# A change to a kernel

A Trainium2 kernel in Tile. Each change is traced through the code before it is run; then its result is given, and at the end why.

## The inputs

From the reference program:

~~~python
D_MODEL = 1024
BATCH = 1
SEQ = 1024
DEPTH = 1
D_MIX = D_MODEL
D_RWKV = D_MIX // 2
D_CONV = D_MIX - D_RWKV
HEAD_DIM = 64
N_RWKV_HEADS = D_RWKV // HEAD_DIM
N_CONV_GROUPS = D_CONV // HEAD_DIM
W_LORA = 32
A_LORA = 32
V_LORA = 32
G_LORA = 96
CONV_WIDTH = 31
FFN_CONV_WIDTH = 3
D_FF = 2816
GLU_COLS = 2 * D_CONV
RWKV_COLS = 3 * D_RWKV + W_LORA + A_LORA + G_LORA
COLS_FIRST = GLU_COLS + RWKV_COLS
COLS_REST = COLS_FIRST + V_LORA
RMS_EPS = 1e-6
LN_EPS = 1e-5
GN_EPS = 64e-5
kernel_name = "rwkv7_conformer_hymba_convffn_trunk"
_drawn_inputs = setup_inputs
def setup_inputs(seed: int = 0) -> dict:
    key = jax.random.key(seed)
    ks = iter(jax.random.split(key, 40))
    f32 = jnp.float32
    def nrm(shape, scale):
        return jax.random.normal(next(ks), shape, f32) * scale
    def unif(shape, lo, hi):
        return jax.random.uniform(next(ks), shape, f32, lo, hi)
    L, Lr = DEPTH, DEPTH - 1
    return {
        "x": nrm((BATCH, SEQ, D_MODEL), 1.0),
        "w_in_first": nrm((D_MODEL, COLS_FIRST), D_MODEL ** -0.5),
        "mu_first": unif((RWKV_COLS,), 0.0, 1.0),
        "w_in_rest": nrm((Lr, D_MODEL, COLS_REST), D_MODEL ** -0.5),
        "mu_rest": unif((Lr, RWKV_COLS + V_LORA), 0.0, 1.0),
        "vres_v0": nrm((Lr, D_RWKV), 0.5),
        "vres_up": nrm((Lr, V_LORA, D_RWKV), 0.1),
        "decay_w0": unif((L, D_RWKV), -6.0, 1.0),
        "decay_up": nrm((L, W_LORA, D_RWKV), 0.1),
        "iclr_a0": nrm((L, D_RWKV), 0.5),
        "iclr_up": nrm((L, A_LORA, D_RWKV), 0.1),
        "gate_up": nrm((L, G_LORA, D_RWKV), G_LORA ** -0.5),
        "k_k": 0.85 + nrm((L, D_RWKV), 0.05),
        "k_a": 1.0 + nrm((L, D_RWKV), 0.05),
        "r_k": nrm((L, N_RWKV_HEADS, HEAD_DIM), 0.1),
        "lnx_g": 1.0 + nrm((L, D_RWKV), 0.05),
        "lnx_b": nrm((L, D_RWKV), 0.01),
        "cconv_w": nrm((L, CONV_WIDTH, D_CONV), CONV_WIDTH ** -0.5),
        "cconv_b": nrm((L, D_CONV), 0.01),
        "cln_g": 1.0 + nrm((L, D_CONV), 0.05),
        "cln_b": nrm((L, D_CONV), 0.01),
        "w_out": nrm((L, D_MIX, D_MODEL), D_MIX ** -0.5),
        "norm_pre_mix": 1.0 + nrm((L, D_MODEL), 0.05),
        "norm_post_mix": 1.0 + nrm((L, D_MODEL), 0.05),
        "norm_pre_ffn": 1.0 + nrm((L, D_MODEL), 0.05),
        "norm_post_ffn": 1.0 + nrm((L, D_MODEL), 0.05),
        "ffn_up": nrm((L, D_MODEL, 2 * D_FF), D_MODEL ** -0.5),
        "ffn_conv_w": nrm((L, FFN_CONV_WIDTH, 2 * D_FF), FFN_CONV_WIDTH ** -0.5),
        "ffn_conv_b": nrm((L, 2 * D_FF), 0.01),
        "ffn_down": nrm((L, D_FF, D_MODEL), D_FF ** -0.5),
    }
def setup_inputs(seed=0):
    import zlib
    import numpy as np
    out = dict(_drawn_inputs(seed))
    spreads = {}
    factors = {'decay_up': 3.732, 'lnx_b': 8.0, 'cconv_b': 4.803, 'cln_b': 8.0, 'ffn_conv_b': 7.022}
    for name, (base, spread) in spreads.items():
        noise = np.random.default_rng([zlib.crc32(name.encode()), seed]).standard_normal(out[name].shape)
        drawn = base * np.exp(spread * noise) if base else spread * noise
        out[name] = __import__('jax').numpy.asarray(drawn.astype(out[name].dtype))
    for name, factor in factors.items():
        out[name] = (out[name] * factor).astype(out[name].dtype)
    return out
~~~

## The kernel

This version passes the check below. Parts that the changes do not touch are left out, as marked.

~~~python
import math
from contextlib import ExitStack, contextmanager
from itertools import cycle
from types import SimpleNamespace
import numpy as np
import concourse.bacc as bacc
import concourse.bass as bass
import concourse.mybir as mybir
import concourse.tile as tile
from concourse.bass_utils import run_bass_kernel_spmd
F32 = mybir.dt.float32
F32R = mybir.dt.float32r
BF16 = mybir.dt.bfloat16
AF = mybir.ActivationFunctionType
ALU = mybir.AluOpType
AX = mybir.AxisListType
PSUM = bass.MemoryType.PSUM
DRAM = bass.MemoryType.DRAM
P = 128
SEQ = 1024
D = 1024
KT = D // P
HALF = 512
QUARTER = 256
CH = 64
NCH = QUARTER // CH
NH = 8
D_RWKV = 512
D_CONV = 512
W_LORA = 32
# ... lines 31 to 36 stand in the diff
GLU = 2 * D_CONV
RMS_EPS = 1e-6
LN_EPS = 1e-5
# ... lines 40 to 46 stand in the diff
PLAIN = FT - JOINT
RAW, MORE_RAW, PAIRS, MORE_PAIRS = 3, 2, 2, 1
PRIO = {"first": -1000, "top": 100000, "rwkv": 1000, "norm": 200000, "conv": 300000, "proj": 400000}
# ... lines 50 to 57 stand in the diff
_o = 0
for _n, _c in PARAMS:
    POFF[_n] = _o
    _o += _c
NPAR = _o
CONSTS = [("ident", 128), ("blk", 128), ("mask", 65), ("scan", 256)]
COFF = {}
_o = 0
for _n, _c in CONSTS:
    COFF[_n] = (_o, _o + _c)
    _o += _c
NCONST = _o
def constants():
    c = np.zeros((P, NCONST), np.float32)
    def put(name, v):
        c[:, COFF[name][0]:COFF[name][1]] = v
    i = np.arange(P)
    put("ident", np.eye(P))
    put("blk", (i[:, None] // 64) == (i[None, :] // 64))
# ... lines 77 to 82 stand in the diff
        self.at = dict(PRIO)
        self.n = 0
        self.low_pool = True
        once = [None]
        self.start = None
        self.homes = {"wr": cycle(once), "wh": cycle(once), "wl": cycle(once)}
    def nm(self, s):
        self.n += 1
        return f"{s}_{self.n}"
    @contextmanager
    def stream(self, name):
        old, self.tc.cur_priority = self.tc.cur_priority, self.at[name]
        yield
        self.at[name], self.tc.cur_priority = self.tc.cur_priority, old
    def bank(self, tag="pb"):
        return self.psum.tile([P, 512], F32, tag=tag, bufs=self.banks[tag], name=self.nm(tag))
    def tl(self, tag, shape, dt=F32):
        return self.mix.tile(shape, dt, tag=tag, bufs=BUFS[tag], name=self.nm(tag))
    def par(self, name, j, n=P):
        c = POFF[name] + j
        return self.params[:n, c:c + 1]
    def con(self, name):
        return self.const[:, COFF[name][0]:COFF[name][1]]
    def mm(self, out, lhsT, rhs, start=True, stop=True, skip=False):
        return self.nc.tensor.matmul(out, lhsT, rhs, start=start, stop=stop, skip_group_check=skip)
    def after(self, i, first):
        self.tc.add_manual_dep(
            i.ins, first.ins.name,
            mybir.DependencyInfo(mybir.DependencyClass.NoSync, mybir.DependencyReason.DATA),
            reason="the bank's first matmul clears it")
    def chain(self, ins):
        for a, b in zip(ins, ins[1:]):
            self.after(b, a)
# ... lines 116 to 125 stand in the diff
    def wtile(self, tag, shape, dt=F32):
        pool = next(self.homes[tag]) or self.wp
        bufs = {self.wp: (RAW, PAIRS), self.wq: (MORE_RAW, MORE_PAIRS)}[pool][tag != "wr"]
        return pool.tile(shape, dt, tag=tag, bufs=bufs, name=self.nm(tag))
    def weight(self, src, shape, home=None, held=None, kept=None):
        with self.tc.high_priority():
            raw = (self.f2p.tile(shape, F32, tag="f2", name=self.nm("wr")) if held is self.hp else
                   self.wtile("wr", shape))
            with ExitStack() as gate:
                if self.start is not None:
                    gate.enter_context(self.tc.issue_after(self.start.ins))
                self.load = self.nc.sync.dma_start(raw, src)
            if held:
                hi, lo = self.pair("w", held)
            elif home:
                hi, lo = (home[0].tile(shape, F32R, tag=t, bufs=BUFS[t], name=self.nm("wm")) for t in home[1:])
            else:
                hi, lo = (self.wtile(t, shape, F32R) for t in ("wh", "wl"))
            if kept and kept[0]:
                self.nc.scalar.copy(hi, raw)
                self.nc.sync.dma_start(lo.bitcast(F32), kept[1])
            else:
                self.low = self.split(hi, lo, raw, self.low_pool)[1]
        if kept and not kept[0]:
            self.nc.sync.dma_start(kept[1], lo.bitcast(F32))
        return hi, lo
    def setup(self):
        nc, tc, ctx, a = self.nc, self.tc, self.ctx, self.a
        pool = lambda name, **kw: ctx.enter_context(tc.tile_pool(name=name, bufs=1, **kw))
        self.cp = pool("const")
        self.small = ctx.enter_context(tc.tile_pool(name="small", bufs=4))
        self.wp = ctx.enter_context(tc.tile_pool(name="wp", bufs=1))
        self.wq = ctx.enter_context(tc.tile_pool(name="wq", bufs=1))
        self.hp = ctx.enter_context(tc.tile_pool(name="hp", bufs=2 * KT))
        self.dp = pool("dram", space=DRAM)
        self.rowp = pool("rowp")
        self.psum = pool("psum", space=PSUM)
        cp = self.cp
        self.params = cp.tile([P, NPAR], F32, name="params")
        self.const = cp.tile([P, NCONST], F32, name="const")
        with self.stream("first"):
            nc.sync.dma_start(self.const[:, :P], a["consts"][:, :P])
        nc.sync.dma_start(self.params, a["params"])
        nc.sync.dma_start(self.const[:, P:], a["consts"][:, P:])
        self.mhalf = cp.tile([P, 8], F32, name="mhalf")
        nc.gpsimd.memset(self.mhalf, -0.5)
        self.mixd = self.dp.tile([SEQ, D], F32, name="mixd")
        self.early = self.dp.tile([EARLY, P, HALF], F32, name="early")
        self.x1d = self.dp.tile([SEQ, D], F32, name="x1d")
        self.ssq = cp.tile([P, 8, 4], F32, name="ssq")
        self.lows = self.dp.tile([22, 2, P, 4, P], F32, name="lows")
        self.sums = self.dp.tile([4, HT, P, 512], F32, name="sums")
        self.plain = self.dp.tile([PLAIN, P, HALF], F32, name="plain")
        self.usums = self.dp.tile([4, P, 512], F32, name="usums")
        self.ecarry = cp.tile([P, 2, 12, 2], F32, name="ecarry")
    def setup_mixer(self, ctx):
        nc, tc, a = self.nc, self.tc, self.a
        pool = lambda name, bufs=1: ctx.enter_context(tc.tile_pool(name=name, bufs=bufs))
        cp = pool("mconst")
        self.mix = pool("mix")
        self.banks = {"pb": 2, "pc": 1, "pe": 2}
        self.xs = [self.psum.tile([P, 512], F32, name=f"xs{g}") for g in range(2)]
        self.wa = cp.tile([P, HALF], F32, name="wa")
        self.dw = cp.tile([P, 16 + 1024], F32, name="dw")
        nc.gpsimd.memset(self.dw[0:64, 528:1040], 0.0)
        self.Y = self.psum.tile([P, 512], F32, name="Y")
        self.lora = cp.tile([G_LORA, D_RWKV], F32, name="lora")
        nc.sync.dma_start(self.lora, a["lora"][:G_LORA, 2])
        self.lw = cp.tile([96, 2, D_RWKV], F32R, name="lw")
        for e in range(2):
            raw = self.wtile("wr", [P, D_RWKV])
            nc.sync.dma_start(raw, a["lora"][:, e])
            nc.scalar.copy(self.lw[:, e], raw[0:96])
            low = self.lw[64:96, e]
            nc.gpsimd.tensor_tensor(low, raw[64:96], low.bitcast(F32), ALU.subtract)
        self.lx = cp.tile([96, 2, QUARTER], F32R, name="lx")
        n = POFF["k_k"]
        self.omu = cp.tile([P, n], F32, name="omu")
        nc.vector.tensor_scalar(self.omu, self.params[:, :n], -1.0, 1.0, ALU.mult, ALU.add)
        self.hw0 = cp.tile([P, 8], F32, name="hw0")
        nc.vector.tensor_scalar(self.hw0, self.params[:, POFF["w0"]:POFF["w0"] + 8], 0.5, None, ALU.mult)
        self.ka = cp.tile([P, 8], F32, name="ka")
# ... lines 208 to 217 stand in the diff
        per = 512 // n
        for b, k0 in enumerate(range(0, KT, per)):
            ps = self.bank(tags[b % len(tags)])
            for i in range(per):
                k = k0 + i
                for t, row in enumerate(rows):
                    o = (k % 4) * P
                    out, src = ps[:, i * n + t * P:i * n + (t + 1) * P], row[k // 4][:, o:o + P]
                    if diags is None:
                        self.transpose(out, src)
                    else:
                        self.mm(out, src, diags[t])
            parts = [(self.par(gname, k0 + i), ps[:, i * n:(i + 1) * n], *hs[k0 + i]) for i in range(per)]
            for g, pv, hi, lo in parts:
                self.mark_hi = nc.scalar.activation(hi[:, toks], pv, AF.Copy, scale=g)
            for g, pv, hi, lo in parts:
                self.mark_lo = nc.vector.scalar_tensor_tensor(lo[:, toks], pv, g, hi[:, toks].bitcast(F32), ALU.mult, ALU.subtract)
    def pair(self, what, pool):
        return tuple(pool.tile([P, HALF], F32R, tag="h", name=self.nm(what)) for _ in range(2))
    def pairs(self, what, pool=None):
        return [self.pair(what, pool or self.hp) for _ in range(KT)]
    def load_rows(self, h, rows):
        for t, row in enumerate(rows):
            rs = slice(h * HALF + t * P, h * HALF + (t + 1) * P)
            for j in range(2):
                self.nc.sync.dma_start(row[j], self.a["x"][rs, j * 512:(j + 1) * 512])
    def norm_rows(self, rows):
        nc = self.nc
        for t, row in enumerate(rows):
            ss = self.small.tile([P, 4], F32, tag="ss", name=self.nm("ss"))
            if t % 2:
                bs = self.small.tile([P, 4, 6], F32, tag="gn", bufs=3, name=self.nm("bs"))[:, 0:2]
                for j in range(2):
                    nc.vector.bn_stats(bs[:, j], row[j])
                nc.vector.bn_aggr(ss[:, 0:2], bs)
                nc.vector.scalar_tensor_tensor(ss[:, 2:3], ss[:, 0:1], ss[:, 0:1], ss[:, 1:2], ALU.mult, ALU.add)
            else:
                for j in range(2):
                    junk = self.tl("pt", [P, 512])
                    nc.scalar.activation(junk, row[j], AF.Square, accum_out=ss[:, j:j + 1])
                nc.vector.tensor_tensor(ss[:, 2:3], ss[:, 0:1], ss[:, 1:2], ALU.add)
            self.rstd(ss[:, 3:4], ss[:, 2:3], 1.0 if t % 2 else 1.0 / D, RMS_EPS)
            nc.scalar.activation(row[0], row[0], AF.Copy, scale=ss[:, 3:4])
            nc.vector.tensor_scalar(row[1], row[1], ss[:, 3:4], None, ALU.mult)
    def project(self, src, m, hs, halves=False, kept=None):
        ps = self.bank()
        low = lambda j: kept and (kept[0], self.lows[kept[1], j, :, :, :m])
        if halves:
            ws = [self.weight(src[j], [P, 4, m], kept=low(j)) for j in range(2)]
            for ts in (slice(0, 256), slice(256, 512)):
                for k in range(KT):
                    (wh, wl), (hi, lo) = ws[k // 4], hs[k]
                    self.mm(ps[:m, ts], wh[:, k % 4], hi[:, ts], start=k == 0, stop=False)
                    self.mm(ps[:m, ts], wh[:, k % 4], lo[:, ts], start=False, stop=False)
                    self.mm(ps[:m, ts], wl[:, k % 4], hi[:, ts], start=False, stop=k == KT - 1)
            return ps
        for j in range(2):
            wh, wl = self.weight(src[j], [P, 4, m], kept=low(j))
            for kk in range(4):
                hi, lo = hs[4 * j + kk]
                first, last = j == 0 and kk == 0, j == 1 and kk == 3
                self.mm(ps[:m], wh[:, kk], hi, start=first, stop=False)
                self.mm(ps[:m], wh[:, kk], lo, start=False, stop=False)
                self.mm(ps[:m], wl[:, kk], hi, start=False, stop=last)
        return ps
    def shift(self, ps, out, mu, h, n=P):
        nc = self.nc
        m = self.params[:n, mu:mu + 1]
        with self.tc.high_priority():
            nc.scalar.activation(out, ps[:n], AF.Copy, scale=self.omu[:n, mu:mu + 1])
            if h == 1:
                nc.vector.scalar_tensor_tensor(
                    out[:, 0:1], self.carry[:n, mu:mu + 1], m, out[:, 0:1], ALU.mult, ALU.add)
            else:
                nc.vector.tensor_copy(self.carry[:n, mu:mu + 1], ps[:n, HALF - 1:HALF])
            nc.vector.scalar_tensor_tensor(
                out[:, 1:], ps[:n, :HALF - 1], m, out[:, 1:], ALU.mult, ALU.add)
    def wa_in(self, h, hs, st):
        nc = self.nc
        ps = self.project(self.a["w_wa"], 64, hs, kept=(h, 21))
        wa = self.wa[0:64]
        self.shift(ps, wa, POFF["mu_wa"], h, 64)
        nc.scalar.activation(wa[:W_LORA], wa[:W_LORA], AF.Tanh)
        st["wa"] = wa
    def gate_in(self, h, hs, st):
        nc = self.nc
        ps = self.project(self.a["w_g"], G_LORA, hs, kept=(h, 20))
        g = self.tl("gd", [G_LORA, HALF])
        self.shift(ps, g, POFF["mu_g"], h, G_LORA)
        nc.scalar.activation(g, g, AF.Tanh, scale=0.5)
        nc.vector.tensor_scalar(g, g, 0.5, 0.5, ALU.mult, ALU.add)
        st["g"] = g
    def rkv_in(self, h, hs, st, name):
        name, pp = name
        j = "rkv".index(name)
        if name == "v":
            t = self.tl("v", [P, 2, HALF])
        else:
            t = self.row("row", 4).rearrange("p (l t) -> p l t", l=2)
        for l in range(2):
            i = 4 * j + 2 * pp + l
            ps = self.project(self.a["w_in"][i], P, hs, h == 0 and name == "k" and pp == l == 0, (h, i))
            self.shift(ps, t[:, l], POFF["mu_r"] + i, h)
        st[name, pp] = t
    def glu_in(self, h, hs, st, i):
        nc, a = self.nc, self.a
        ps2 = self.project(a["w_in"][16 + i], P, hs, kept=(h, 16 + i))
        c = self.tl("c", [P, CONV_W - 1 + HALF])
        with self.tc.high_priority():
            nc.scalar.activation(c[:, CONV_W - 1:], ps2, AF.Tanh, scale=0.5)
        ps1 = self.project(a["w_in"][12 + i], P, hs, kept=(h, 12 + i))
        if h == 0:
            nc.gpsimd.memset(c[:, :CONV_W - 1], 0.0)
        else:
            nc.gpsimd.tensor_copy(c[:, :CONV_W - 1], self.ccarry[:, i])
        with self.tc.high_priority():
            if h == 0 and i == 3:
                t = self.tl("t2", [P, HALF])
                nc.scalar.copy(t, ps1)
                ps1 = t
            nc.vector.scalar_tensor_tensor(c[:, CONV_W - 1:], c[:, CONV_W - 1:], 1.0, ps1, ALU.add, ALU.mult)
# ... lines 339 to 374 stand in the diff
        tok = slice(off, off + QUARTER)
        w3 = lambda t: t.rearrange("p l (c t) -> p l c t", c=NCH)
        flat = lambda t: t.rearrange("p l t -> p (l t)")
        temp = lambda: self.tl("pt", [P, 2, QUARTER])
        halves = [slice(l * QUARTER, (l + 1) * QUARTER) for l in range(2)]
        w.GE = self.small.tile([P, NCH, NH], F32, tag="GE", bufs=2, name=self.nm("GE"))
        w.AR, w.BK = (self.tl("l8", [P, 4, NCH, 2, CH]) for _ in range(2))
        kk4 = self.tl("kk", [P, 4, QUARTER])
        for e in range(2):
            x, hi, lo = st["wa"][32 * e:32 * e + 32, tok], slice(32 * e, 32 * e + 32), slice(32 - 32 * e, 64 - 32 * e)
            nc.scalar.copy(self.lx[hi, e], x)
            nc.scalar.copy(self.lx[64:96, e], x)
            nc.vector.tensor_tensor(self.lx[lo, e], x, self.lx[hi, e].bitcast(F32), ALU.subtract)
        for pp in range(2):
            k, kk = st["k", pp][:, :, tok], kk4[:, 2 * pp:2 * pp + 2]
            ss = self.bank("pe")
            for l in range(2):
                nc.scalar.activation(kk[:, l], k[:, l], AF.Square, scale=self.par("k_k", 2 * pp + l))
            self.mm(ss, self.con("blk"), flat(kk))
            nc.vector.tensor_scalar(flat(kk), ss, 1e-24, None, ALU.max)
            yield
        nc.scalar.activation(kk4, kk4, AF.Ln)
        nc.scalar.activation(kk4, kk4, AF.Exp, scale=-0.5)
        for pp in range(2):
            r, k = (st[n, pp][:, :, tok] for n in "rk")
            ar, bk = w.AR[:, 2 * pp:2 * pp + 2], w.BK[:, 2 * pp:2 * pp + 2]
            kk, sg, aa, e = kk4[:, 2 * pp:2 * pp + 2], temp(), temp(), temp()
            wf, av = self.bank("pe"), self.bank("pe")
            for l in range(2):
                p = 2 * pp + l
                cs = slice(p * P, (p + 1) * P)
                so = halves[l]
                self.mm(wf[:, so], self.lw[:, 0, cs], self.lx[:, 0])
                self.mm(av[:, so], self.lw[:, 1, cs], self.lx[:, 1])
                nc.scalar.activation(sg[:, l], wf[:, so], AF.Tanh, bias=self.hw0[:, p:p + 1], scale=0.5)
                nc.scalar.activation(aa[:, l], av[:, so], AF.Tanh, bias=self.hw0[:, 4 + p:5 + p], scale=0.5)
            yield
            nc.vector.tensor_scalar(flat(sg), flat(sg), 1.0, None, ALU.add)
            for l in range(2):
                nc.vector.tensor_tensor_scan(sg[:, l], self.con("scan"), sg[:, l], 0.0, ALU.mult, ALU.add)
                nc.vector.scalar_tensor_tensor(kk[:, l], k[:, l], self.par("k_k", 2 * pp + l), kk[:, l],
                                               ALU.mult, ALU.mult)
            nc.scalar.activation(e, sg, AF.Exp, scale=-0.5 * DECAY)
            nc.scalar.activation(sg, sg, AF.Exp, scale=0.5 * DECAY)
            nc.vector.tensor_tensor(ar[:, :, :, 0, 1:], w3(kk)[:, :, :, 1:], w3(e)[:, :, :, :CH - 1], ALU.mult)
            nc.gpsimd.tensor_copy(ar[:, :, :, 0, 0:1], w3(kk)[:, :, :, 0:1])
            nc.vector.tensor_tensor(ar[:, :, :, 1, :], w3(r), w3(e), ALU.mult)
            yield
            gd = self.small.tile([P, 2 * NCH], F32, tag="gd", bufs=4, name=self.nm("gd"))
            last = w3(e)[:, :, :, CH - 1]
            nc.scalar.copy(gd.rearrange("p (l c) -> p l c", l=2), last)
            for hd in range(2):
                nc.scalar.copy(w.GE[64:128, :, 4 * pp + hd:4 * pp + hd + 3:2],
                               last[64 * hd:64 * hd + 64].rearrange("p l c -> p c l"))
            nc.vector.scalar_tensor_tensor(flat(kk), flat(aa), 1.0, flat(kk), ALU.add, ALU.mult)
            nc.vector.scalar_tensor_tensor(bk[:, :, :, 1, :], w3(kk), -0.5, w3(sg), ALU.mult, ALU.mult)
            for l in range(2):
                p = 2 * pp + l
                nc.scalar.activation(aa[:, l], aa[:, l], AF.Identity,
                                     bias=self.ka[:, 4 + p:5 + p], scale=self.ka[:, p:p + 1])
            nc.vector.tensor_tensor(aa, aa, k, ALU.mult)
            nc.vector.tensor_tensor(bk[:, :, :, 0, :], w3(aa), w3(sg), ALU.mult)
            for l in range(2):
                nc.vector.scalar_tensor_tensor(aa[:, l], r[:, l], self.par("r_k", 2 * pp + l), aa[:, l],
                                               ALU.mult, ALU.mult)
            w.GD.append(gd)
            w.bon.append(aa)
            yield
    def scores(self, w, j):
        nc = self.nc
        AR, BK = w.AR, w.BK
        if j == 0:
            w.L = self.tl("l8", [P, NCH * NH, CH])
        Lq = w.L
        mask = lambda o: self.con("mask")[:, o:o + CH].unsqueeze(1).broadcast_to([P, 4, CH])
        for c in (2 * j, 2 * j + 1):
            CA = self.tl("ca", [P, NH, CH])
            w.CA.append(CA)
            two = [self.bank("pe") for _ in range(2)]
            part = lambda t, hd, p: t[64 * hd:64 * hd + 64, p, c].rearrange("p a t -> p (a t)")
            self.chain([self.mm(two[hd][:, p * P:(p + 1) * P], part(BK, hd, p), part(AR, hd, p))
                        for p in range(4) for hd in range(2)])
            for hd in range(2):
                pv = two[hd].rearrange("p (u a t) -> p u a t", u=4, a=2)
                us = slice(c * NH + hd, (c + 1) * NH, 2)
                nc.vector.tensor_tensor(Lq[:, us], pv[:, :, 0], mask(0), ALU.mult)
                nc.vector.tensor_tensor(CA[:, hd::2], pv[:, :, 1], mask(1), ALU.mult)
    def keys(self, w):
# ... lines 463 to 467 left out
        for c in range(NCH):
            ps = self.bank("pe")
            for p in range(4):
                self.transpose(ps[:, p * P:(p + 1) * P], w.BK[:, p, c].rearrange("p a t -> p (a t)"))
            CK = self.tl("ck", [P, NH, CH])
            w.CK.append(CK)
            nc.scalar.copy(CK, ps.rearrange("p (h t) -> p h t", h=NH))
        w.RT = RT = self.tl("l8", [P, NCH * NH, CH])
        rv = RT.rearrange("p (c q d) t -> p d q c t", c=NCH, q=4)
        for hd in range(2):
            for l in range(2):
                ls = slice(2 * l, 2 * l + 2)
                nc.scalar.copy(rv[64:128, hd, ls], w.AR[64 * hd:64 * hd + 64, ls, :, 1])
    def bonus(self, w):
        nc = self.nc
        for pp in range(2):
            bo = self.bank("pe")
            b = w.bon[pp]
            self.mm(bo, self.con("blk"), b.rearrange("p l t -> p (l t)"))
            nc.vector.tensor_tensor(b, bo.rearrange("p (l t) -> p l t", l=2),
                                    w.st["v", pp][:, :, w.off:w.off + QUARTER], ALU.mult)
    def inverses(self, w):
        nc = self.nc
        Lq = w.L
        nc.scalar.copy(Lq[96:128, :, 0:32], Lq[96:128, :, 32:64])
# ... lines 493 to 499 left out
        for j in range(1, 15):
            n = 15 - j
            tmp = self.small.tile([P, 56], F32, tag="sub", bufs=1, name=self.nm("sub"))
# ... lines 503 to 505 left out
            nc.vector.tensor_tensor(dv[:, j + 1:, :j], dv[:, j + 1:, :j], tv, ALU.add)
    def merge(self, w):
# ... lines 508 to 520 left out
        ps = self.bank("pe")
# ... lines 522 to 550 left out
        def done(c, ps):
            us = slice(8 * c, 8 * c + 8)
            nc.scalar.copy(RT[0:32, us, 32:64], heads(ps[0:32, 0:256]))
            if c % 2:
                cs = slice(c - 1, c + 1)
# ... lines 556 to 558 left out
        for c in range(NCH):
            tm = heads(self.dw[32:64, 256 * (c % 2):256 * (c % 2) + 256])
            ps = self.bank("pe")
            ins = []
# ... lines 563 to 584 left out
    def recurrence(self, w, c, mixr, last):
# ... lines 586 to 607 left out
        ins = []
# ... lines 609 to 615 left out
        for g, gs in enumerate(groups):
            ins = []
# ... lines 618 to 627 left out
    def finish(self, w, j, mixr):
# ... lines 629 to 643 left out
        ps, gp = self.bank("pe"), self.bank("pe")
# ... lines 645 to 650 left out
        for p in range(4):
            nc.scalar.activation(ms[:, p], ps[:, p * P:(p + 1) * P], AF.Identity,
                                 bias=self.par("lnx_b", p), scale=self.par("lnx_g", p))
        for pp in range(2):
            two = ms[:, 2 * pp:2 * pp + 2]
            nc.vector.tensor_tensor(two, two, w.bon[pp][:, :, j * P:(j + 1) * P], ALU.add)
        nc.vector.tensor_tensor(ms, ms, gp.rearrange("p (a t) -> p a t", a=4), ALU.mult)
    def w_out(self, h, mixr, co, behind=None):
# ... lines 659 to 661 left out
        else:
            acts = []
            for _ in range(2):
                two = [self.tl("l8", [P, 4, HALF], F32R) for _ in range(2)]
# ... lines 666 to 686 left out
        for ch in range(4):
# ... lines 688 to 690 left out
            for k2 in range(KT // 2):
                wh, wl = self.weight(self.a["w_out"][ch, k2], [P, 2, 256], (self.mix, "ca", "ck") if h else None)
                if ch == 1 and k2 == 0:
                    mark = self.load
                for t in range(4):
                    for kk in range(2):
                        k = 2 * k2 + kk
                        hi, lo = acts[k]
# ... lines 699 to 710 left out
    def setup_ffn(self, ctx):
        nc, tc = self.nc, self.tc
        pool = lambda name, bufs=1: ctx.enter_context(tc.tile_pool(name=name, bufs=bufs))
        cp = pool("fconst")
        self.turn = cycle([lambda: self.xs[0], lambda: self.xs[1]]
                          + [lambda t=t: Trunk.bank(self, t) for t in ("pe", "pe", "pb", "pb")])
        self.bank = lambda tag="pb": self.Y if tag == "pn2" else Trunk.bank(self, "pc") if tag == "pn" else next(self.turn)()
# ... lines 718 to 729 left out
        return (self.rowp if tag == "row" else self.nrowp).tile([P, D], F32, tag=tag, bufs=n, name=self.nm(tag))
    def norm_ffn(self, h, row, piece, hs, ahead=2, tags=("pn",), dg=None, pool=None):
# ... lines 732 to 769 left out
    def taps(self, h, i, br, ps, acc):
# ... lines 771 to 785 left out
    def ffn_pair(self, h, hs, i, temp, out=None):
# ... lines 787 to 792 left out
        gate = pss[0] if h else accs[0]
# ... lines 794 to 804 left out
        wh, wl = w
        for k, (hi, lo) in enumerate(hs):
# ... lines 807 to 828 left out
    def act_sums(self, h0, h1, S):
        nc = self.nc
        f = lambda t: t.bitcast(F32)
        add = lambda o, x, y: nc.vector.tensor_tensor(o, x, y, ALU.add)
# ... lines 833 to 836 left out
        for k in range(4):
            a11, a12, a21, a22 = h0[k], h0[4 + k], h1[k], h1[4 + k]
            two = [p.tile([P, D], F32R, tag=t, bufs=4, name=self.nm("s")) for p, t in ((self.nrowp, "nrow"), (self.rowp, "row"))]
# ... lines 840 to 842 left out
            def copy(src):
                r = self.f2p.tile([P, HALF], F32, tag="f2", name=self.nm("r"))
                nc.scalar.copy(r, src)
                return r
# ... lines 847 to 864 left out
    def shared(self, i, S, A22, act0, act1, raws):
# ... lines 866 to 869 left out
        def add(out, x, y):
            with self.tc.high_priority():
                nc.vector.tensor_tensor(out, x, y, ALU.add)
        if raws is None:
            T = lambda n: self.weight(kview(self.usums[n - 1]), [P, 4, P])
            b22 = lambda: self.weight(up[FT + i, 1], [P, 4, P])
        else:
# ... lines 877 to 880 left out
                t3 = self.wtile("wr", [P, HALF])
                self.four_sums(b11, b12, b21, b22r, t3)
            def pair(raw):
                with self.tc.high_priority():
                    hi, lo = (self.wtile(t, [P, HALF], F32R) for t in ("wh", "wl"))
                    self.low = self.split(hi, lo, raw, True)[1]
                return kview(hi), kview(lo)
            T = lambda n: pair((b12, b11, t3, b21)[n - 1])
# ... lines 889 to 893 left out
        W = temp()
# ... lines 895 to 901 left out
        two = [temp() for _ in range(2)]
# ... lines 903 to 919 left out
        for src, dst in work:
# ... lines 921 to 943 left out
    def ffn_down(self, acts):
# ... lines 945 to 949 left out
        T = lambda n: lambda j: self.sums[n - 1, j]
# ... lines 951 to 959 left out
        def product(banks, src, wt, start, after, then=lambda j: None, held=(), soon=True):
            ops, n = [], HT - len(held)
            for j in range(HT):
                with first():
                    hi, lo = self.pair("a", self.h1p)
                    self.split(hi, lo, src(j))
                    then(j)
                wh, wl = self.weight(wt(j), [P, 512], held=self.h1p if j % 2 else None) if j < n else held[j - n]
                op = (hi, wh), (hi, wl), (lo, wh)
                if j >= n:
                    ops.append(op)
                else:
                    for t in range(4):
                        mms(banks[t], t, op, start and j == 0, j == HT - 1)
            ins = []
            for t in range(4):
                for i, op in enumerate(ops):
                    ins += mms(banks[t], t, op, False, i == len(held) - 1)
                with first() if soon else ExitStack():
                    after(t)
            self.chain(ins)
        def mms(ps, t, op, start, stop):
            return [self.mm(ps, a[:, t * P:(t + 1) * P], w, start=start and i == 0, stop=stop and i == 2, skip=True)
                    for i, (a, w) in enumerate(op)]
        def norm(h, t, c, f, src, junk):
            nc.scalar.activation(junk, src, AF.Square, accum_out=self.fss[:, 4 * h + t, c:c + 1])
            tt(f, src, self.post_ffn[:, c * 512:(c + 1) * 512], ALU.mult)
        s1, s7 = halves(), halves()
        product(X, lambda j: A11[j], B(0, 0), True, lambda t: nc.scalar.copy(s1[t], X[t]))
        product(Y, s3, T(3), True, lambda t: nc.scalar.copy(s7[t], Y[t]))
        c11 = four()
        product(X, lambda j: A12[j], B(1, 0), False, lambda t: norm(
            0, t, 0, c11[t], X[t], self.f2p.tile([P, 512], F32, tag="f2", name=self.nm("junk"))))
# ... lines 993 to 999 left out
        def after5(j):
            hold(j, 3)
            tt(A11[j], A22[j], A11[j], ALU.subtract)
        def after6(j):
            hold(j)
            tt(A12[j], A12[j], A11[j], ALU.subtract)
        product(Y, lambda j: A22[j], T(4), False, lambda t: tt(c21[t], s1[t], Y[t]), after4)
        product(X, lambda j: A22[j], T(1), True, lambda t: tt(s7[t], s7[t], X[t]), after5)
# ... lines 1008 to 1020 left out
        product(Y, lambda j: A11[j], T(2), True, second, after6, soon=False)
        product(X, lambda j: A12[j], B(1, 1), False, last, held=late)
    def run(self):
        nc = self.nc
        self.setup()
        sts = [{}, {}]
        with ExitStack() as ctx:
            self.setup_mixer(ctx)
            h0 = self.mixer(sts)
        with ExitStack() as ctx:
            self.setup_ffn(ctx)
            h1 = []
            norm = self.norm_ffn(1, lambda: self.row("nrow", 4),
                                 lambda: self.f2p.tile([P, HALF], F32, tag="f2", name=self.nm("m")), h1, 4,
                                 ("pn", "pn2"), pool=self.h1p)
            sums = self.weight_sums()
            temp = lambda: self.f2p.tile([P, HALF], F32, tag="f2", name=self.nm("acc"))
            act = lambda: self.ap.tile([P, HALF], F32, tag="act", name=self.nm("act"))
            one = [self.ffn_pair(0, h0, i, temp, act()) for i in range(EARLY, PLAIN)]
            both = [[act() for _ in range(JOINT)] for _ in range(2)]
            turn = cycle((True, False))
            self.gates(h0, *both, lambda: self.beside(*[norm] if len(h1) == 0 else [norm, sums] if next(turn) else []))
            list(norm)
            S = [[] for _ in range(5)]
# ... lines 1045 to 1048 left out
            list(ss)
            list(sums)
            raws = [self.h1p.tile([P, HALF], F32, tag="h", name=self.nm("b")) for _ in range(8)]
            for n, i in enumerate(range(PLAIN, FT)):
                self.shared(i, S, h1[4:], both[0][n], both[1][n], raws[n % 2 * 4:n % 2 * 4 + 4] if n else None)
            kept = []
            for i in range(0, 8, 2):
                two = self.row("row", 4)
                nc.sync.dma_start(two.rearrange("p (i t) -> p i t", i=2), self.early[i:i + 2].rearrange("i p t -> p i t"))
                kept += [two[:, :HALF], two[:, HALF:]]
            back = [self.hp.tile([P, HALF], F32, tag="h", name=self.nm("act")) for _ in range(PLAIN + EARLY - 8)]
# ... lines 1060 to 1065 left out
    def mixer(self, sts):
        nc, tc = self.nc, self.tc
        W = [None] * 4
        mixes = [None] * 2
        def project(h, hs, names):
            with self.stream("proj"):
                for n in names.split():
                    if n == "w":
                        self.wa_in(h, hs, sts[h])
                    elif n == "g":
                        self.gate_in(h, hs, sts[h])
                    elif n[0] == "u":
                        self.glu_in(h, hs, sts[h], int(n[1]))
                    else:
                        self.rkv_in(h, hs, sts[h], (n[0], int(n[1])))
        def weave(*parts):
            with self.stream("rwkv"):
                parts = list(parts)
                while parts:
                    parts = [p for p in parts if next(p, parts) is None]
        def quarter(q):
            W[q] = SimpleNamespace(off=(q % 2) * QUARTER, st=sts[q // 2], GD=[], bon=[], R=[], CA=[], CK=[])
            return self.elementwise(W[q])
        def chunk(q, c):
            with self.stream("rwkv"):
                if c == 0:
                    W[q].R.append(self.R)
                self.values(W[q], c)
                self.recurrence(W[q], c, mixes[q // 2], q == 3 and c == NCH - 1)
        def step(fn, q, *args):
            if q < 4:
                with self.stream("rwkv"):
                    fn(W[q], *args)
        def prepare(q):
# ... lines 1100 to 1105 left out
            step(self.scores, q, 0)
            step(self.scores, q, 1)
            if q == 2:
                c(2)
                c(3)
                f(1)
                c = f = lambda i: None
            c(1)
            step(self.keys, q)
            step(self.inverses, q)
            if q != 2:
                step(self.bonus, q)
            c(2)
            if q % 2:
                weave(self.merge(W[q]))
            c(3)
            f(0)
# ... lines 1123 to 1136 stand in the diff
        cut = lambda t: (t[:, :512], t[:, 512:])
        with self.stream("norm"):
            two = [self.tl("l8", [P, 2, D]) for _ in range(2)]
            rows = [cut(two[t // 2][:, t % 2]) for t in range(4)]
            with self.stream("first"):
                self.load_rows(0, rows)
            hs = self.pairs("h")
            for b in range(2):
                two = rows[2 * b:2 * b + 2]
                self.norm_rows(two)
                self.channels(two, "pre_mix", hs, slice(b * QUARTER, (b + 1) * QUARTER), ("pe", "pb", "pb"))
        self.R = self.tl("r", [P, NH, CH])
        nc.vector.memset(self.R[64:128], 0.0)
        project(0, hs, "k0 w k1 r0 r1")
        with self.stream("norm"):
            two = self.tl("mixr", [P, 2, D])
            rows = [cut(two[:, t]) for t in range(2)]
            rows += [tuple(self.tl(n, [P, 512]) for _ in range(2)) for n in ("ck", "co")]
            self.load_rows(1, rows)
            with tc.issue_after(self.mark_hi.ins), tc.issue_after(self.mark_lo.ins):
                self.norm_rows(rows)
        weave(quarter(0))
# ... lines 1159 to 1182 stand in the diff
        prepare(3)
        with self.stream("top"):
            h0 = []
# ... lines 1186 to 1194 stand in the diff
                if i % 2 == 0:
                    two = self.row("row", 4)
                nc.sync.dma_start(self.early[i], self.ffn_pair(0, h0, i, piece, two[:, i % 2 * HALF:(i % 2 + 1) * HALF]))
        prepare(4)
        with self.stream("proj"):
            self.start = self.w_out(1, mixes[1], [sts[1]["co", i] for i in range(4)], W[3].merged)
        return h0
def pack(ins):
    f = lambda n: np.asarray(ins[n], np.float32)
    out = {}
    out["x"] = f("x").reshape(SEQ, D)
    w = f("w_in_first")
    def kmajor(cols):
        m = cols.shape[1]
        return np.ascontiguousarray(cols.reshape(2, 4, P, m).transpose(0, 2, 1, 3))
    q0 = GLU
    starts = [q0 + i * P for i in range(12)] + [i * P for i in range(8)]
    out["w_in"] = np.stack([kmajor(w[:, s:s + P]) for s in starts])
# ... lines 1213 to 1215 left out
    lora = np.zeros((P, 3, D_RWKV), np.float32)
# ... lines 1217 to 1220 left out
    out["lora"] = lora
    def rows(m, nk):
        return np.ascontiguousarray(m.reshape(nk, P, 2, 512).transpose(2, 0, 1, 3))
    out["w_out"] = np.ascontiguousarray(
        f("w_out")[0].reshape(KT // 2, 2, P, 4, 256).transpose(3, 0, 2, 1, 4))
    out["ffn_down"] = rows(f("ffn_down")[0], FT)
    up = f("ffn_up")[0]
    out["ffn_up"] = np.ascontiguousarray(up.reshape(2, 4, P, 2 * FT, P).transpose(3, 0, 2, 1, 4))
    mu = f("mu_first")
    def pad(v):
        r = np.zeros(P, np.float32)
        r[:v.size] = v
        return r
    o = 3 * D_RWKV
    vals = {
        "mu_r": mu[:512], "mu_k": mu[512:1024], "mu_v": mu[1024:1536],
# ... lines 1237 to 1250 stand in the diff
def build(nc, arrays):
    a = {n: nc.dram_tensor(n, v.shape, F32, kind="ExternalInput").ap() for n, v in arrays.items()}
    a["out"] = nc.dram_tensor("out", (SEQ, D), F32, kind="ExternalOutput").ap()
    with tile.TileContext(nc, schedule_with_timeline_sim=True) as tc, ExitStack() as ctx:
        Trunk(ctx, tc, a).run()
def kernel(**inputs):
    arrays = pack(inputs)
    nc = bacc.Bacc("TRN2", target_bir_lowering=False, num_devices=1, dynamic_dma_scratch_size=1024)
    build(nc, arrays)
    res = run_bass_kernel_spmd(nc, [arrays], core_ids=[0])
    return np.asarray(res.results[0]["out"]).reshape(np.shape(inputs["x"]))
~~~

## The check

Each version is built for the chip and then run in the instruction-level simulator with its race detector on. The run must end, and the outputs must be finite and agree with the reference within bounds. A version can fail by a data race, a semaphore race, a deadlock, NaN or inf, wrong values, a read of memory that it has not written, or a refusal by the build. The simulator fills memory that was never written with NaN and refuses most reads of bytes that still belong to an earlier tile. Tile gives a tile its slot at its first write; tiles of one tag take their slots in the order in which the code first writes them, while other ready work may be reordered; a deadlock over slots is found when the kernel is built. The race detector takes semaphore waits and drains, with what follows from them, as order. Queue order serves between TensorE's matmuls and transposes, except in the row-tile case below; on another engine it does not order a compute instruction's write after an earlier compute instruction's read, whatever the distance. It also counts as data races, when nothing orders them, two engines on one PSUM bank and 32-partition quadrant, reads included; two matmuls from different row tiles of one tiling mode into one bank and quadrant; and two Pool instructions in which different Q7 cores both read or both write the same 16 partitions, the cores being counted from each operand's start partition. A wait on an engine's compute instruction covers its earlier compute instructions. Most reads of SBUF or PSUM bytes last written under another tensor's name are refused, padding included.

## Change 1, to the kernel above

~~~diff
--- before.py
+++ after.py
@@ -31,6 +31,10 @@
 A_LORA = 32
 G_LORA = 96
 CONV_W = 31
+HALO = CONV_W - 1
+SPAN = 116
+FRESH = SPAN - HALO
+NFREQ = SPAN // 2 + 1
 D_FF = 2816
 FT = D_FF // P
 HT = FT // 2
@@ -40,7 +44,7 @@
 GN_EPS = 64e-5
 HELD = 5
 DECAY = math.exp(-0.5)
-BUFS = {"v": 2, "gd": 1, "pt": 6, "kk": 1, "l8": 5, "ca": 6, "ck": 6, "r": 2,
+BUFS = {"v": 2, "gd": 1, "pt": 5, "kk": 1, "l8": 5, "ca": 6, "ck": 6, "r": 2,
         "mixr": 1, "co": 4, "po": 1, "c": 4, "t2": 2}
 EARLY = 9
 JOINT = 13
@@ -50,8 +54,8 @@
 PARAMS = [
     ("mu_r", 4), ("mu_k", 4), ("mu_v", 4), ("mu_wa", 1), ("mu_g", 1),
     ("k_k", 4), ("k_a", 4), ("r_k", 4), ("lnx_g", 4), ("lnx_b", 4),
-    ("w0", 4), ("a0", 4), ("cb", 4), ("cln_g", 4), ("cln_b", 4),
-    ("pre_mix", 8), ("pre_ffn", 8), ("cw", 4 * CONV_W),
+    ("w0", 4), ("a0", 4), ("cln_g", 4), ("cln_b", 4),
+    ("pre_mix", 8), ("pre_ffn", 8),
     ("fw", 3 * 2 * FT), ("fb", 2 * FT),
 ]
 POFF = {}
@@ -77,6 +81,22 @@
     put("mask", (i[:, None] % CH) <= np.arange(-1, CH)[None, :])
     put("scan", (np.arange(QUARTER) % CH != 0)[None, :])
     return c
+def waves():
+    angle = 2 * np.pi / SPAN * (np.arange(SPAN)[:, None] * np.arange(NFREQ)[None, :] % SPAN)
+    cos, sin = np.cos(angle), np.sin(angle)
+    w = np.zeros((P, 3 * P + FRESH), np.float64)
+    w[:SPAN, 0:NFREQ] = cos
+    w[:SPAN, 64:64 + NFREQ] = sin
+    times = np.where(np.arange(NFREQ) % (SPAN // 2) == 0, 1, 2)[:, None] / (2 * SPAN)
+    w[0:NFREQ, P:P + FRESH] = (times * cos.T)[:, :FRESH]
+    w[64:64 + NFREQ, P:P + FRESH] = (times * sin.T)[:, :FRESH]
+    w[P - 1, P:P + FRESH] = 1
+    o = P + FRESH
+    w[:CONV_W, o:o + NFREQ] = w[:CONV_W, o + 64:o + 64 + NFREQ] = cos[:CONV_W]
+    o += P
+    w[:CONV_W, o:o + NFREQ] = -sin[:CONV_W]
+    w[:CONV_W, o + 64:o + 64 + NFREQ] = sin[:CONV_W]
+    return w.astype(np.float32)
 class Trunk:
     def __init__(self, ctx, tc, a):
         self.ctx, self.tc, self.nc, self.a = ctx, tc, tc.nc, a
@@ -116,10 +136,10 @@
     def transpose(self, out, in_, n=P):
         self.nc.tensor.transpose(out, in_, self.con("ident")[:n, :n])
     def rstd(self, out, ssum, scale, eps, tag="var"):
-        n = out.shape[1]
+        m, n = out.shape
         v = self.small.tile([P, 8], F32, tag=tag, bufs=2, name=self.nm("var"))
-        self.nc.vector.tensor_scalar(v[:, :n], ssum, scale, eps, ALU.mult, ALU.add)
-        self.nc.gpsimd.tensor_tensor(out, v[:, :n], self.mhalf[:, :n], ALU.pow)
+        self.nc.vector.tensor_scalar(v[:m, :n], ssum, scale, eps, ALU.mult, ALU.add)
+        self.nc.gpsimd.tensor_tensor(out, v[:m, :n], self.mhalf[:m, :n], ALU.pow)
     def split(self, hi, lo, src, pool=False):
         eng = self.nc.gpsimd if pool else self.nc.vector
         return self.nc.scalar.copy(hi, src), eng.tensor_tensor(lo, src, hi.bitcast(F32), ALU.subtract)
@@ -208,10 +228,11 @@
         ka = self.params[:, POFF["k_a"]:POFF["k_a"] + 4]
         nc.vector.tensor_scalar(self.ka[:, 0:4], ka, 0.5, None, ALU.mult)
         nc.vector.tensor_scalar(self.ka[:, 4:8], ka, -0.5, 1.0, ALU.mult, ALU.add)
-        cw = self.params[:, POFF["cw"]:POFF["cw"] + 4 * CONV_W]
-        nc.vector.tensor_scalar(cw, cw, 0.5, None, ALU.mult)
         self.carry = cp.tile([P, n], F32, name="carry")
-        self.ccarry = cp.tile([P, 4, 32], F32, name="ccarry")[:, :, :CONV_W - 1]
+        self.ccarry = cp.tile([P, 4, HALO], F32, name="ccarry")
+        self.wave = cp.tile([P, 2, P + FRESH], F32R, name="wave")
+        self.tapf = cp.tile([P, 2, D_CONV], F32, name="tapf")
+        self.xy = cp.tile([P, 2, D_CONV], F32R, name="xy")
     def channels(self, rows, gname, hs, toks, tags=("pn",), diags=None):
         nc = self.nc
         n = len(rows) * P
@@ -339,36 +360,70 @@
         if h == 0:
             nc.gpsimd.tensor_copy(self.ccarry[:, i], c[:, HALF:])
         st["c", i] = c
-    def conv(self, st, i):
-        nc = self.nc
-        c, co, acc = st["c", i], self.tl("co", [P, HALF]), self.bank("pc")
-        st["co", i] = co
-        w = lambda j: self.par("cw", i * CONV_W + j)
-        nc.scalar.activation(acc, c[:, :HALF], AF.Identity, scale=w(0), bias=self.par("cb", i))
-        for j in range(1, CONV_W):
-            out = co if j == CONV_W - 1 else acc
-            nc.vector.scalar_tensor_tensor(out, c[:, j:j + HALF], w(j), acc, ALU.mult, ALU.add)
-    def conv_norm(self, st):
-        nc = self.nc
-        co = [st["co", i] for i in range(4)]
-        for t in range(4):
-            sl = slice(t * P, (t + 1) * P)
+    def conv_setup(self):
+        nc = self.nc
+        raw, tap, cb = (self.tl("pt", [P, 512]) for _ in range(3))
+        nc.sync.dma_start(raw[:, :3 * P + FRESH], self.a["waves"])
+        nc.sync.dma_start(tap[:CONV_W], self.a["taps"][:CONV_W])
+        nc.sync.dma_start(cb[0:1], self.a["taps"][CONV_W:])
+        n = P + FRESH
+        nc.scalar.copy(self.wave[:, 0], raw[:, :n])
+        nc.vector.tensor_tensor(self.wave[:, 1], raw[:, :n], self.wave[:, 0].bitcast(F32), ALU.subtract)
+        for e in range(2):
+            ps = self.bank("pc")
+            self.mm(ps, raw[:CONV_W, n + e * P:n + (e + 1) * P], tap[:CONV_W])
+            nc.scalar.copy(self.tapf[:, e], ps)
+        hi, lo = (self.tl("pt", [P, 512], F32R) for _ in range(2))
+        nc.scalar.copy(hi[0:1], cb[0:1])
+        nc.vector.tensor_tensor(lo[0:1], cb[0:1], hi[0:1].bitcast(F32), ALU.subtract)
+        for e, t in enumerate((hi, lo)):
+            nc.sync.dma_start(self.xy[P - 1:P, e].bitcast(F32), t[0:1].bitcast(F32))
+    def conv(self, st):
+        nc = self.nc
+        co = [self.tl("co", [P, HALF]) for _ in range(4)]
+        hi, lo = self.xy[:, 0], self.xy[:, 1]
+        swap = lo.bitcast(F32)
+        n = P - 1
+        def product(w, k):
+            ps = self.bank("pc")
+            m = w.shape[2]
+            for i, (a, b) in enumerate(((0, hi), (0, lo), (1, hi))):
+                self.mm(ps[:m], w[:k, a], b[:k], start=i == 0, stop=i == 2)
+            return ps
+        def two(k, src):
+            nc.scalar.copy(hi[:k], src[:k])
+            nc.vector.tensor_tensor(lo[:k], src[:k], hi[:k].bitcast(F32), ALU.subtract)
+        for b in range(6):
+            t0 = min(b * FRESH, HALF - FRESH)
             ps = self.bank("pc")
             for i in range(4):
-                self.transpose(ps[:, i * P:(i + 1) * P], co[i][:, sl])
-            bs = self.small.tile([P, 6], F32, tag="cs", name=self.nm("bs"))
+                self.transpose(ps[:SPAN, i * P:(i + 1) * P], st["c", i][:, t0:t0 + SPAN])
+            two(SPAN, ps)
+            ps = product(self.wave[:, :, :P], SPAN)
+            y = self.tl("t2", [P, D_CONV])
+            nc.vector.tensor_tensor(y[:n], ps[:n], self.tapf[:n, 0], ALU.mult)
+            nc.vector.tensor_tensor(swap[0:64], ps[64:128], self.tapf[64:128, 1], ALU.mult)
+            nc.vector.tensor_tensor(swap[64:n], ps[0:n - 64], self.tapf[0:n - 64, 1], ALU.mult)
+            nc.vector.tensor_tensor(y[:n], y[:n], swap[:n], ALU.add)
+            two(n, y)
+            ps = product(self.wave[:, :, P:], P)[:FRESH]
+            bs = self.small.tile([P, 6], F32, tag="cs", name=self.nm("bs"))[:FRESH]
             nc.vector.bn_stats(bs, ps)
-            mv = self.small.tile([P, 4], F32, tag="cs", name=self.nm("mv"))
+            mv = self.small.tile([P, 4], F32, tag="cs", name=self.nm("mv"))[:FRESH]
             nc.vector.bn_aggr(mv[:, 0:2], bs)
-            self.rstd(mv[:, 2:3], mv[:, 1:2], 1.0, LN_EPS, "cv")
-            xn = self.tl("t2", [P, D_CONV])
+            self.rstd(mv[:, 2:3], mv[:, 1:2], 1.0, LN_EPS, "gv")
+            xn = self.tl("t2", [P, D_CONV])[:FRESH]
             nc.vector.tensor_scalar(xn, ps, mv[:, 0:1], mv[:, 2:3], ALU.subtract, ALU.mult)
             ps = self.bank("pc")
             for i in range(4):
-                self.transpose(ps[:, i * P:(i + 1) * P], xn[:, i * P:(i + 1) * P])
+                self.transpose(ps[:, i * P:i * P + FRESH], xn[:, i * P:(i + 1) * P], FRESH)
             for i in range(4):
-                st["normed"] = nc.scalar.activation(co[i][:, sl], ps[:, i * P:(i + 1) * P], AF.Silu,
+                nc.scalar.activation(co[i][:, t0:t0 + FRESH], ps[:, i * P:i * P + FRESH], AF.Identity,
                                      bias=self.par("cln_b", i), scale=self.par("cln_g", i))
+            yield
+        for i in range(4):
+            nc.scalar.activation(co[i], co[i], AF.Silu)
+            st["co", i] = co[i]
     def elementwise(self, w):
         nc = self.nc
         st, off = w.st, w.off
@@ -1123,14 +1178,9 @@
             f(1)
             if q in (0, 2):
                 weave(self.merge(W[q]), quarter(q + 1))
-        def conv(h, i, behind=None):
-            with ExitStack() as gate, self.stream("conv"):
-                if behind is not None:
-                    gate.enter_context(tc.issue_after(behind.ins))
-                self.conv(sts[h], i)
-        def conv_norm(h):
+        def conv(h):
             with self.stream("conv"):
-                self.conv_norm(sts[h])
+                list(self.conv(sts[h]))
         def channels(rows, hs):
             with self.stream("norm"):
                 self.channels(rows, "pre_mix", hs, slice(0, HALF), ("pe", "pb", "pb"))
@@ -1159,24 +1209,21 @@
         project(0, hs, "v0 v1 g")
         prepare(0)
         project(0, hs, "u0 u1")
-        conv(0, 0)
-        conv(0, 1, W[0].mark)
         project(0, hs, "u2 u3")
+        with self.stream("conv"):
+            self.conv_setup()
+        conv(0)
         hs = self.pairs("h")
         channels(rows, hs)
         mixes[0] = self.tl("mixr", [P, 4, HALF])
         prepare(1)
         project(1, hs, "k0 k1 w r0 r1")
         weave(quarter(2))
-        conv(0, 2, W[1].mark)
-        conv(0, 3, W[1].mark)
-        conv_norm(0)
         project(1, hs, "u0 u1 u2 u3")
         prepare(2)
         project(1, hs, "v0 v1 g")
         step(self.bonus, 2)
-        conv(1, 0, sts[0]["normed"])
-        conv(1, 1, sts[0]["normed"])
+        conv(1)
         with self.stream("proj"):
             self.w_out(0, mixes[0], [sts[0]["co", i] for i in range(4)])
         mixes[1] = self.tl("mixr", [P, 4, HALF])
@@ -1186,9 +1233,6 @@
             dg = self.tl("kk", [P, 4, QUARTER]).rearrange("p a (b t) -> p (a b) t", b=2)
             list(self.norm_ffn(0, lambda: self.row("row", 4), lambda: self.tl("pt", [P, HALF]), h0, 2,
                                ("pb",), dg))
-        conv(1, 2, W[3].mark)
-        conv(1, 3)
-        conv_norm(1)
         with self.stream("proj"):
             piece = lambda: self.tl("pt", [P, HALF])
             for i in range(EARLY):
@@ -1237,14 +1281,15 @@
         "mu_wa": pad(mu[o:o + 64]), "mu_g": pad(mu[o + 64:]),
         "k_k": f("k_k")[0], "k_a": f("k_a")[0], "r_k": f("r_k")[0].reshape(-1),
         "lnx_g": f("lnx_g")[0], "lnx_b": f("lnx_b")[0], "w0": f("decay_w0")[0], "a0": f("iclr_a0")[0],
-        "cb": f("cconv_b")[0], "cln_g": f("cln_g")[0], "cln_b": f("cln_b")[0],
+        "cln_g": f("cln_g")[0], "cln_b": f("cln_b")[0],
         "pre_mix": f("norm_pre_mix")[0], "pre_ffn": f("norm_pre_ffn")[0],
-        "cw": f("cconv_w")[0].reshape(CONV_W, 4, P).transpose(1, 0, 2).reshape(-1),
         "fw": f("ffn_conv_w")[0].reshape(-1), "fb": f("ffn_conv_b")[0],
     }
     out["params"] = np.ascontiguousarray(
         np.concatenate([vals[n].reshape(c, P) for n, c in PARAMS]).T)
     out["consts"] = constants()
+    out["waves"] = waves()
+    out["taps"] = np.concatenate([f("cconv_w")[0].reshape(CONV_W, D_CONV), f("cconv_b")[0].reshape(1, D_CONV)])
     out["post_mix"] = f("norm_post_mix")
     out["post_ffn"] = f("norm_post_ffn")
     return out
~~~

### Trace

1. The hunks, in order.
   - Constants: `HALO`=30, `SPAN`=116, `FRESH`=86, `NFREQ`=59.
   - `BUFS["pt"]` goes from 6 to 5 (tiles of [128, 512] F32, 2 KiB a partition).
   - `PARAMS` loses `cb` and `cw`.
   - `waves()` is added, a [128, 470] table.
   - `rstd` takes its partition count from `out`.
   - `setup_mixer`: `ccarry` is resized; `wave` [128,2,214], `tapf` and `xy` [128,2,512] are new.
   - `conv_setup` is new (five `pt` tiles, bank `pc`). `conv` is rewritten with DFT matmuls (four `co`, two `t2` per block, bank `pc`).
   - The mixer calls `conv_setup` and `conv(0)` before `channels(rows, hs)`, and `conv(1)` once.
   - `pack` drops `cb` and `cw` and adds `waves` and `taps`.

2. Table layout. Forward columns are 0..127 (cos 0..58, sin 64..122). Inverse columns are 128..213. The tap columns start at 214 and 342 and end at 470 = `3 * P + FRESH`, within the 512 of `raw`. The slices `n + e * P` with n = 214 match.

3. Arithmetic. With X = Xc − iXs and conj(W) = Wc + iWs, the cosine part is XcWc + XsWs and the sine part XsWc − XcWs. `tapf[:, 0]` holds Wc in both halves; `tapf[:, 1]` holds −Ws at rows 0..58 and Ws at 64..122. `swap[0:64]` takes rows 64..127 (XsWs) and `swap[64:n]` takes rows 0..62 (−XcWs), so the signs agree. The division by `2 * SPAN` carries the 0.5 that `cw` used to have, and bins 0 and 58 count once. The bias rides on row 127, where the inverse is 1. Output t reads inputs up to 85+30 = 115, so nothing wraps. This closes.

4. Block trips. t0 = 0, 86, 172, 258, 344, then min(430, 426) = 426. The last read ends at 426+116 = 542, the width of `c`. Columns 426..429 of `co` are written twice by ScalarE with the same mathematical value, and dependency tracking covers that pair.

5. Written bytes of `xy`. The forward product reads rows 0..115, written by `two(SPAN, ps)`. The inverse reads 0..127: 0..126 come from `two(n, y)` and 127 from the DMA in `conv_setup`. Rows 59..63 and 123..126 are products of zero columns, all written. Each `two` stops below row 127, so the bias survives. This closes.

6. Operand legality. `swap[0:64]` and `swap[64:n]` each have one PSUM and one SBUF input on the same start quadrant, which satisfies the Trainium skill's VectorE rules: one PSUM tensor, and no two SBUF inputs in different quadrants. The transposes use identity slices of 128 and 86 rows, matching their inputs. Only one `pc` bank is live at a time, and each is read out before the next is written.

7. Do four `co` tiles in `conv(0)` fit? Before them `rows` holds two `co` slots until `channels(rows, hs)`, which is later in code. `co[2]` therefore waits for `channels`. `channels` needs the `h` tiles (freed by `project(0, ...)`) and banks `pe`/`pb`, none of which `conv(0)` holds. Ready work may be reordered, so this wait alone makes no cycle.

8. Now `pt` at 5. In `elementwise`, each `pp` does `kk, sg, aa, e = kk4[...], temp(), temp(), temp()`, three `pt` tiles, and ends with `w.bon.append(aa)`. So each quarter keeps two `aa` tiles. Their last printed reader is `finish`: `nc.vector.tensor_tensor(two, two, w.bon[pp][:, :, j * P:(j + 1) * P], ALU.add)`, and both j = 0 and j = 1 are needed for the whole tile.

9. Count for quarter 1, coded in `weave(self.merge(W[q]), quarter(q + 1))` at the end of `prepare(0)`.
   - Held from quarter 0: two `bon` tiles.
   - pp = 0: `sg`, `aa`, `e` make five. After its last step `sg` and `e` go, leaving three.
   - pp = 1: the Tanh lines write `sg` and `aa`, which makes five.
   - Then `nc.scalar.activation(e, sg, AF.Exp, scale=-0.5 * DECAY)` first-writes `e` while `sg` (its input) and `aa` (read later) are live. That is a sixth tile.

   The old 6 fitted exactly. With 5, `e` must wait for a quarter-0 `bon` tile.

10. Can `finish` of quarter 0 run while that `e` waits? It writes into the half's `mixr`, and `mixes[0] = self.tl("mixr", [P, 4, HALF])` is set just before `prepare(1)`, so it is coded in `prepare(1)` or later. The definitions of `c` and `f` are left out. The printed order in `prepare` is `step(self.scores, q, 0)`, `step(self.scores, q, 1)`, `c(1)`, keys, inverses, bonus, `c(2)`, merge, `c(3)`, `f(0)`, `f(1)`. The second half of quarter 0's tokens needs chunk 3, whose call `c(3)` stands after the scores of quarter 1. So `f(1)` comes after them in code.

11. Which slots tie them? `scores` takes `two = [self.bank("pe") for _ in range(2)]` for each chunk, and `finish` takes `ps, gp = self.bank("pe"), self.bank("pe")`. `pe` has two banks, and tiles of a tag are first written in code order. So quarter 0's `finish` can take `pe` only after every `pe` tile of quarter 1's scores, keys and bonus. In `scores` chunk 0 the chain covers p = 0..3. p = 2 and 3 read `AR` and `BK` of pp = 1, and `ar[:, :, :, 1, :]` of pp = 1 is a product with `w3(e)`. Without `e` these matmuls cannot run, the two banks are not read out, and later `pe` tiles get none.

12. The cycle: `e` of quarter 1, pp = 1, waits for a `pt` slot; the slot waits for `finish(W[0], 1)`; that waits for `pe`; `pe` waits for quarter 1's scores; the scores wait for `e`. Is any link loose? Reordering of ready work does not help, since `finish`'s bank is barred by tag order, not by priority. Could a `bon` tile be freed sooner? `bonus` works in place on it, and `finish` still reads it by name. The cycle holds.

13. `conv_setup` itself: raw, tap, cb, then hi, lo make five `pt` tiles, with raw and tap finished before hi. They come after quarter 1's `e` in tag order, so they queue behind the stuck one as well.

14. Space: `wave`, `tapf` and `xy` add 1712 + 4096 + 4096 bytes; one `pt` and the dropped parameters give back about 2.5 KiB. Other pool sizes stand in omitted lines, so the total cannot be formed.

15. Weighing. The arithmetic, row ranges and engine operands close. The certain fault is the lowered `pt` count: six live tiles against five slots, with the release behind `pe` tiles that need the waiting tile. It does not depend on the schedule, and the build should find it as a slot deadlock. A refusal for lack of space is the lesser possibility.

Verdict before the run: it deadlocks (chance of passing: 5 in 100).

### Result

The version deadlocked.

~~~text
DeadlockException: Deadlock detected!
Tile po_826_5074 (needed by I-5075, InstDMACopy from kernel.py::744) is waiting for a slot of tag 'po' of pool 'mix' (bufs=1); all of that tag's slots are held by po_809_4940.
Tile pt_243_1455 (needed by I-1492, InstActivation from kernel.py::472) is waiting for a slot of tag 'pt' of pool 'mix' (bufs=5); all of that tag's slots are held by pt_137_761, pt_143_796, pt_232_1354, pt_241_1453, pt_242_1454.
Tile c_559_3398 (needed by I-3437, InstTensorCopy from kernel.py::353) is waiting for a slot of tag 'c' of pool 'mix' (bufs=4); all of that tag's slots are held by c_256_1578, c_271_1661, c_286_1744, c_301_1827.
Tile pe_408_2289 (needed by I-2291, InstMatmult from kernel.py::127) is waiting for a slot of tag 'pe' of pool 'psum' (bufs=2); all of that tag's slots are held by pe_405_2274, pe_406_2275.
Tile kk_537_3272 (needed by I-3280, InstActivation from kernel.py::447) is waiting for a slot of tag 'kk' of pool 'mix' (bufs=1); all of that tag's slots are held by kk_227_1202.
Tile row_504_3107 (needed by I-3145, InstActivation from kernel.py::308) is waiting for a slot of tag 'row' of pool 'rowp' (bufs=4); all of that tag's slots are held by row_467_2904, row_482_2985, row_66_426, row_96_596.
Tile pb_520_3189 (needed by I-3196, InstMatmult from kernel.py::127) is waiting for a slot of tag 'pb' of pool 'psum' (bufs=2); all of that tag's slots are held by pb_505_3108, pb_512_3148.
Tile wh_529_3232 (needed by I-3234, InstTensorCopy from kernel.py::165) is waiting for a slot of tag 'wh' of pool 'wp' (bufs=2); all of that tag's slots are held by wh_522_3192, wh_525_3210.
Tile wl_530_3233 (needed by I-3235, InstDMACopy from kernel.py::166) is waiting for a slot of tag 'wl' of pool 'wp' (bufs=2); all of that tag's slots are held by wl_523_3193, wl_526_3211.
[cut]
~~~

## Trying a fix

Steps 8 to 12 found it: `pt_243_1455`, needed at line 472, is quarter 1's `e` for `pp = 1`, with all five `pt` slots held; `pe_408_2289` waits behind `pe_405_2274` and `pe_406_2275`. `conv_setup` repeats the slip, wanting three tiles beside four `bon` tiles. The message is cut.

~~~diff
--- before.py
+++ after.py
@@ -45,6 +45,6 @@
 HELD = 5
 DECAY = math.exp(-0.5)
-BUFS = {"v": 2, "gd": 1, "pt": 5, "kk": 1, "l8": 5, "ca": 6, "ck": 6, "r": 2,
-        "mixr": 1, "co": 4, "po": 1, "c": 4, "t2": 2}
+BUFS = {"v": 2, "gd": 1, "pt": 6, "kk": 1, "l8": 5, "ca": 6, "ck": 6, "r": 2,
+        "mixr": 1, "co": 4, "po": 1, "c": 4, "t2": 1}
 EARLY = 9
 JOINT = 13
@@ -1206,4 +1206,6 @@
             with tc.issue_after(self.mark_hi.ins), tc.issue_after(self.mark_lo.ins):
                 self.norm_rows(rows)
+        with self.stream("conv"):
+            self.conv_setup()
         weave(quarter(0))
         project(0, hs, "v0 v1 g")
@@ -1211,6 +1213,4 @@
         project(0, hs, "u0 u1")
         project(0, hs, "u2 u3")
-        with self.stream("conv"):
-            self.conv_setup()
         conv(0)
         hs = self.pairs("h")
~~~

Six `pt` slots hold quarter 1's peak, and `conv_setup` now runs before any `bon` tile exists. One `t2` slot pays for the sixth `pt`: in the printed code `y` is dead before `xn` is written, so one suffices and the space total stays. Left-out lines may use `t2` or `pc`, and the total may already have been too large. Another slot cycle around the new `conv` could have been hidden. Passing is somewhat likelier than not. Chance of passing: 64 in 100.

The patched version was refused by the build.

~~~text
DOES NOT COMPILE: [INTERNAL_ERROR] [NCC_INLA001] Unhandled exception with message: === BIR verification failed ===
Reason: Instruction output is consumed by FP32r matmult I-1905 but is not rounded to FP32r
Instruction: I-1910
Opcode: TensorTensor
Instruction Source: (TensorTensor: I-1910)Source Kernel "kernel:"File "kernel.py",line 405
Output index: 0
Argument AP:
Access Pattern: [[1024,64],[1,512]]
Offset: 512
Memory Location: {xy_129}@SB<0,100832>(128x4096)#Internal DebugInfo: <xy_129||[128, 2, 512]>
[cut]
~~~

### A second try, on top of the first

The first cause stands: the slot deadlock is gone and a fault that it hid now shows. The build refuses output I-1910, a TensorTensor at line 405, because an FP32r matmult, I-1905, consumes it unrounded. Its pattern covers 64 partitions and 512 columns at offset 512 of `xy_129`. That is `swap[0:64]`, where `swap = lo.bitcast(F32)` and `lo` is `self.xy[:, 1]`, which both products read as FP32r. `swap[64:n]` is the same slip. The change brought both in. A repair has to keep these plain fp32 products out of `xy`; writing them as F32R would round them. `y` can take the swapped halves first, then `ps[:n]` the cosine product in place, and `y` their sum, with no new tile. The message is cut. The bias DMAs bitcast `xy` too, as `weight` does with `lo`, so they stay.

~~~diff
--- before.py
+++ after.py
@@ -383,5 +383,4 @@
         co = [self.tl("co", [P, HALF]) for _ in range(4)]
         hi, lo = self.xy[:, 0], self.xy[:, 1]
-        swap = lo.bitcast(F32)
         n = P - 1
         def product(w, k):
@@ -402,8 +401,8 @@
             ps = product(self.wave[:, :, :P], SPAN)
             y = self.tl("t2", [P, D_CONV])
-            nc.vector.tensor_tensor(y[:n], ps[:n], self.tapf[:n, 0], ALU.mult)
-            nc.vector.tensor_tensor(swap[0:64], ps[64:128], self.tapf[64:128, 1], ALU.mult)
-            nc.vector.tensor_tensor(swap[64:n], ps[0:n - 64], self.tapf[0:n - 64, 1], ALU.mult)
-            nc.vector.tensor_tensor(y[:n], y[:n], swap[:n], ALU.add)
+            nc.vector.tensor_tensor(y[0:64], ps[64:128], self.tapf[64:128, 1], ALU.mult)
+            nc.vector.tensor_tensor(y[64:n], ps[0:n - 64], self.tapf[0:n - 64, 1], ALU.mult)
+            nc.vector.tensor_tensor(ps[:n], ps[:n], self.tapf[:n, 0], ALU.mult)
+            nc.vector.tensor_tensor(y[:n], y[:n], ps[:n], ALU.add)
             two(n, y)
             ps = product(self.wave[:, :, P:], P)[:FRESH]
~~~

Compute writes into `xy` now come only from `two`, with F32R outputs. The new order reads both halves of `ps` before overwriting them, each product has one PSUM and one SBUF input from one start quadrant, and slots and space do not change. Left are the bias DMA into `xy`, which has a precedent in `weight`, and whatever the simulator finds in values or races. Passing is likely. Chance of passing: 77 in 100.

The patched version passed the check.

The run confirms both tries together for the build and the simulator; the patched version was not run on a chip. The patch cures both faults. For the second it moves the fp32 products out of `xy` and leaves the arithmetic the same: in the refused version, too, no printed matmult read them there. It gives up one `t2` slot, so `y` and `xn` of neighbouring steps no longer overlap in two slots. Moving `conv_setup` was not tested alone: beside four `bon` tiles it would wait for a release, which no message shows to be a deadlock. A plain F32 tile for the swapped halves would also mend the second fault, given the space.

## Why change 1 failed

The rule that decides the slot fault is Tile's, as the check states it: a slot is given at a tile's first write, and tiles of one tag are first written in code order. Before the change six `pt` slots held the whole overlap of two quarters, so no wait for `finish` arose.

The second fault has a rule of its own, which the build's refusal gives: the output of a compute instruction such as this TensorTensor, when an FP32r matmult consumes it, has to be rounded to FP32r. A bitcast of the tile to F32 makes the output plain fp32 and leaves the bytes where the matmult reads them. In the refused version the fp32 products were overwritten by the lower part from `two(n, y)` before the inverse product read it. The refused output also carries a later number than the matmult named as its consumer, so the test likely does not go by the order of events. The older convolution had no matmuls and met no such rule.

On a chip. The build stops while the instructions are being ordered, so no program exists and nothing reaches a chip.

The trace in hindsight. Steps 8 to 12 decided the first run, and step 9's count is confirmed tile by tile. Step 11's stuck `scores` chunk is confirmed by the two held `pe` banks.

Step 10 rested on left-out lines, the definitions of `c` and `f`; the printed part of the message does not show quarter 0's `finish` as a waiter. Step 13 fits the four `c` tiles still held, since `conv(0)` waits on `conv_setup`. Step 7 on `co` and the arithmetic of step 3 are borne out by the pass of the patched version. Step 14's sum was left open; the patched version fits.

Step 6 looked at quadrants and PSUM inputs of the `swap` lines, and not at the dtype through which they write a tile that matmuls read as F32R. So step 15's statement that the engine operands close was too wide. The slot deadlock hid that fault.

To carry over. When a change lowers a tag's slot count, count the live tiles at the widest overlap of two loop passes, with those that a list such as `w.bon` keeps, and check whether the release needs another tag whose earlier tiles wait on the new one. When it borrows an F32R matmul operand as scratch, check that every compute write into it is rounded.
